# A change to a kernel

A Trainium2 kernel in Tile. Each change is traced through the code before it is run; then its result is given, and at the end why.

## The inputs

From the reference program:

~~~python
D_MODEL = 1024
BATCH = 1
SEQ = 512
DEPTH = 1
CHUNK = 64
EPS = 1e-6
POOL_WINDOWS = (2, 4, 8, 16)
POOL_WIDTH = D_MODEL
POOL_GROUP = POOL_WIDTH // len(POOL_WINDOWS)
LRU_WIDTH = D_MODEL
LRU_BLOCKS = 16
LRU_BLOCK = LRU_WIDTH // LRU_BLOCKS
CONV_WIDTH = 4
LRU_C = 8.0
SB_HEADS = 8
SB_HEAD_DIM = 128
SB_WIDTH = SB_HEADS * SB_HEAD_DIM
Q_BLOCK = 128
N_BRANCH = 3
IN_COLS = POOL_WIDTH + LRU_WIDTH + 3 * SB_WIDTH + N_BRANCH * D_MODEL
D_FF = ((8 * D_MODEL + 3 * 256 - 1) // (3 * 256)) * 256
kernel_name = "hybrid_pool_rglru_stickbreak_block"
_drawn_inputs = setup_inputs
def setup_inputs(seed: int = 0) -> dict:
    key = jax.random.key(seed)
    ks = jax.random.split(key, 24)
    f32 = jnp.float32
    nrm = lambda k, shape, s: jax.random.normal(k, shape, f32) * s
    u = jax.random.uniform(ks[13], (DEPTH, LRU_WIDTH), f32, minval=0.9, maxval=0.999)
    p = u ** (1.0 / LRU_C)
    lru_lambda = jnp.log(p) - jnp.log1p(-p)
    return {
        "x": nrm(ks[0], (BATCH, SEQ, D_MODEL), 1.0),
        "norm_mix": 1.0 + nrm(ks[1], (DEPTH, D_MODEL), 0.02),
        "w_in": nrm(ks[2], (DEPTH, D_MODEL, IN_COLS), D_MODEL ** -0.5),
        "b_gate": nrm(ks[3], (DEPTH, N_BRANCH * D_MODEL), 0.01),
        "w_pool": nrm(ks[4], (DEPTH, len(POOL_WINDOWS), POOL_GROUP, POOL_GROUP), POOL_GROUP ** -0.5),
        "pool_scale": 1.0 + nrm(ks[5], (DEPTH, POOL_WIDTH), 0.1),
        "conv_w": nrm(ks[6], (DEPTH, CONV_WIDTH, LRU_WIDTH), CONV_WIDTH ** -0.5),
        "conv_b": nrm(ks[7], (DEPTH, LRU_WIDTH), 0.01),
        "w_rg": nrm(ks[8], (DEPTH, LRU_BLOCKS, LRU_BLOCK, LRU_BLOCK), LRU_BLOCK ** -0.5),
        "b_rg": nrm(ks[9], (DEPTH, LRU_WIDTH), 0.01),
        "w_ig": nrm(ks[10], (DEPTH, LRU_BLOCKS, LRU_BLOCK, LRU_BLOCK), LRU_BLOCK ** -0.5),
        "b_ig": nrm(ks[11], (DEPTH, LRU_WIDTH), 0.01),
        "lru_lambda": lru_lambda,
        "q_norm": 1.0 + nrm(ks[14], (DEPTH, SB_HEAD_DIM), 0.02),
        "k_norm": 1.0 + nrm(ks[15], (DEPTH, SB_HEAD_DIM), 0.02),
        "w_branch": nrm(ks[16], (DEPTH, N_BRANCH, D_MODEL, D_MODEL), D_MODEL ** -0.5),
        "w_out": nrm(ks[17], (DEPTH, D_MODEL, D_MODEL), D_MODEL ** -0.5),
        "norm_ffn": 1.0 + nrm(ks[18], (DEPTH, D_MODEL), 0.02),
        "w_ffn_gate": nrm(ks[19], (DEPTH, D_MODEL, D_FF), D_MODEL ** -0.5),
        "w_ffn_up": nrm(ks[20], (DEPTH, D_MODEL, D_FF), D_MODEL ** -0.5),
        "w_ffn_down": nrm(ks[21], (DEPTH, D_FF, D_MODEL), D_FF ** -0.5),
    }
def setup_inputs(seed=0):
    import zlib
    import numpy as np
    out = dict(_drawn_inputs(seed))
    spreads = {}
    factors = {'norm_mix': 3.849,
     'b_gate': 8.0,
     'b_rg': 56.405,
     'b_ig': 48.043,
     'q_norm': 8.0,
     'k_norm': 8.0,
     'norm_ffn': 4.571,
     'conv_b': 6.204}
    for name, (base, spread) in spreads.items():
        noise = np.random.default_rng([zlib.crc32(name.encode()), seed]).standard_normal(out[name].shape)
        drawn = base * np.exp(spread * noise) if base else spread * noise
        out[name] = __import__('jax').numpy.asarray(drawn.astype(out[name].dtype))
    for name, factor in factors.items():
        out[name] = (out[name] * factor).astype(out[name].dtype)
    return out
~~~

## The kernel

This version passes the check below. Parts that the changes do not touch are left out, as marked.

~~~python
from contextlib import ExitStack
import concourse.bass as bass
import concourse.tile as tile
from concourse import mybir
from concourse.masks import make_identity
from concourse._compat import with_exitstack
F32 = mybir.dt.float32
F32R = mybir.dt.float32r
BF16 = mybir.dt.bfloat16
AF = mybir.ActivationFunctionType
ALU = mybir.AluOpType
AX = mybir.AxisListType
PSUM = bass.MemoryType.PSUM
P = 128
S = 512
D = 1024
KT = D // P
NS = S // P
DFF = 2816
NF = DFF // P
EPS = 1e-6
# ... lines 22 to 24 left out
VEC_SIZES = [
    ("norm_mix", 8), ("b_gate", 24), ("pool_scale", 8), ("conv_w", 32), ("conv_b", 8),
    ("b_rg", 8), ("b_ig", 8), ("lru_lambda", 8), ("q_norm", 1), ("k_norm", 1), ("norm_ffn", 8),
]
VOFF = {}
_o = 0
for _n, _s in VEC_SIZES:
    VOFF[_n] = _o
    _o += _s
NV = _o
ZSEG = {3: (0, 512), 0: (512, 128), 2: (640, 384), 1: (1024, 256)}
ZW = 1280
WTSEG = {0: (0, 0, 4), 1: (512, 1, 3), 3: (896, 2, 2), 2: (1152, 2, 2)}
WTW = 1408
@with_exitstack
def layer_kernel(ctx: ExitStack, tc: tile.TileContext, x, xt, vecs, w_in, w_pool, w_rg, w_ig,
                 w_branch, w_out, w_fg, w_fu, w_fd, out):
    nc = tc.nc
    act = nc.scalar.activation
    dve = nc.vector
    cst = ctx.enter_context(tc.tile_pool(name="cst", bufs=1))
    wp = ctx.enter_context(tc.tile_pool(name="wp", bufs=3))
    mp = ctx.enter_context(tc.tile_pool(name="mp", bufs=8))
    specs = []
    def cols(ap, k0, nk, c0, nc_):
        return ap[k0 * P:(k0 + nk) * P, c0:c0 + nc_].rearrange("(k p) c -> p k c", p=P)
    def add_chunk256(key, ap, c0):
        specs.append((key + (0,), cols(ap, 0, 4, c0, 256), 4, 256))
        specs.append((key + (1,), cols(ap, 4, 4, c0, 256), 4, 256))
    def add_qkv(g):
        for t in range(3):
            add_chunk256(("qkv", g, t), w_in, 2048 + t * 1024 + g * 256)
    def add_gate(br, c):
# ... lines 58 to 68 stand in the diff
        add_gate(1, c)
        add_branch(1, c)
    add_qkv(1)
    for c in range(2, 4):
        add_gate(1, c)
# ... lines 74 to 83 stand in the diff
        add_chunk256(("fg", c), w_fg, c * 256)
        add_chunk256(("fu", c), w_fu, c * 256)
    for e in range(2):
        for k in range(NF // 2):
            specs.append((("fd", e, k), cols(w_fd, 2 * k, 2, e * 512, 512), 2, 512))
    ready = {}
    state = {"i": 0}
    def load_split(src, shape, name, hl_alloc, dma_only=False):
        raw = wp.tile(shape, F32, tag="raw", name="raw" + name)
        nc.sync.dma_start(raw, src)
        hi, lo = hl_alloc(name)
        def split():
            act(hi, raw, AF.Copy)
            dve.tensor_tensor(lo, raw, hi.bitcast(F32), ALU.subtract)
        if dma_only:
            return hi, lo, split
        split()
        return hi, lo
    def emit_next():
        i = state["i"]
        if i >= len(specs):
            return
        key, src, a, b = specs[i]
        state["i"] = i + 1
        ready[key] = load_split(src, [P, a, b], str(i), lambda n: (
            wp.tile([P, a, b], F32R, tag="whi", name="whi" + n),
            wp.tile([P, a, b], F32R, tag="wlo", name="wlo" + n)))
    def weights(*key):
        while key not in ready:
            emit_next()
        while len(ready) < 3 and state["i"] < len(specs):
            emit_next()
        return ready.pop(key)
    def mm3(ps, lh, ll, rh, rl, start, stop):
        nc.tensor.matmul(ps, lh, rh, start=start, stop=False)
        nc.tensor.matmul(ps, lh, rl, start=False, stop=False)
        nc.tensor.matmul(ps, ll, rh, start=False, stop=stop)
    vt = cst.tile([P, NV], F32, tag="vt", name="vt")
    nc.sync.dma_start(vt, vecs)
    def vcol(name, i=0):
        o = VOFF[name] + i
        return vt[:, o:o + 1]
    idn = cst.tile([P, P], F32, tag="idn", name="idn")
    make_identity(nc, idn)
    ones = cst.tile([P, P], F32, tag="ones", name="ones")
    nc.gpsimd.memset(ones, 1.0)
    def rsqrt(y, ms, n, sfx):
        t = cst.tile([P, n], F32, tag="rsq" + sfx, name="rsq" + sfx)
        act(t, ms, AF.Ln)
        act(t, t, AF.Exp, scale=-0.5)
        dve.tensor_tensor(y, t, t, ALU.mult)
        dve.tensor_tensor(y, y, ms, ALU.mult)
# ... lines 136 to 157 stand in the diff
            hl = slot_r(f"hl{k}")
            gcol = vcol("norm_mix", k)
# ... lines 160 to 170 stand in the diff
        make_identity(nc, idb)
        mask = cst.tile([P, P], BF16, tag="mask", name="mask")
        nc.gpsimd.memset(mask, 0.0)
        nc.gpsimd.affine_select(out=mask, in_=mask, compare_op=ALU.is_gt, fill=NEG, base=0,
                                pattern=[[-1, P]], channel_multiplier=1)
        invpos = cst.tile([P, 16], F32, tag="invpos", name="invpos")
        for i in range(16):
            nc.gpsimd.memset(invpos[:, i:i + 1], 1.0 / (i + 1))
        wth = ap1.tile([P, WTW], F32R, tag="wth", name="wth")
        wtl = ap1.tile([P, WTW], F32R, tag="wtl", name="wtl")
        zpad = slice(WTSEG[3][0], WTSEG[3][0] + P)
        nc.gpsimd.memset(wth[:, zpad].bitcast(F32), 0.0)
        nc.gpsimd.memset(wtl[:, zpad].bitcast(F32), 0.0)
        rx16 = cst.tile([P, 16], F32, tag="rx16", name="rx16")
        rx2 = cst.tile([P, 16], F32, tag="rx2", name="rx2")
# ... lines 186 to 200 stand in the diff
                dg = slot(f"dg{s}")
                dve.tensor_scalar(dg[:, 0:P], idn, rx[:, s:s + 1], None, ALU.mult)
                nc.tensor.matmul(ps[:, s * P:(s + 1) * P], ones, dg[:, 0:P], start=True, stop=True)
            dve.tensor_copy(rb, ps)
            for t in range(2):
                for j in range(2):
                    dve.tensor_copy(rx16.rearrange("p (t s j) -> p t s j", t=2, j=2)[:, t, :, j], rx)
            dve.tensor_tensor(rx2, rx16, rx16, ALU.mult)
            dve.tensor_scalar(rx2, rx2, 1.0 / HD, None, ALU.mult)
        qg = cst.tile([P, 1], F32, tag="qg", name="qg")
        dve.tensor_scalar(qg, vcol("q_norm"), QSCALE, None, ALU.mult)
        lam = vt[:, VOFF["lru_lambda"]:VOFF["lru_lambda"] + 8]
        lt = [cst.tile([P, 8], F32, tag=f"lt{i}", name=f"lt{i}") for i in range(5)]
        nlam, eb, ex, s2, acc = lt
        dve.tensor_scalar(nlam, lam, -1.0, None, ALU.mult)
        dve.tensor_tensor(ex, nlam, lam, ALU.min)
        nc.gpsimd.memset(eb, 2.718281828459045)
        nc.gpsimd.tensor_tensor(ex, eb, ex, ALU.pow)
        dve.tensor_scalar(s2, ex, 2.0, None, ALU.add)
        dve.reciprocal(s2, s2)
        dve.tensor_tensor(ex, ex, s2, ALU.mult)
        dve.tensor_tensor(s2, ex, ex, ALU.mult)
        dve.tensor_scalar(acc, s2, 1.0 / 17, 1.0 / 15, ALU.mult, ALU.add)
        for n in (13, 11, 9, 7, 5, 3, 1):
            dve.tensor_tensor(acc, acc, s2, ALU.mult)
            dve.tensor_scalar(acc, acc, 1.0 / n, None, ALU.add)
        dve.tensor_tensor(acc, acc, ex, ALU.mult)
        dve.tensor_scalar(nlam, nlam, 0.0, 0.5, ALU.max, ALU.mult)
        dve.tensor_tensor(acc, acc, nlam, ALU.add)
        cpos = cst.tile([P, 8], F32, tag="cpos", name="cpos")
# ... lines 231 to 254 stand in the diff
            for half in range(2):
                wh, wl = weights(*key, half)
                for h in range(2):
                    for s in (2 * h, 2 * h + 1):
                        ts_ = slice(s * P, (s + 1) * P)
                        for kk in range(4):
                            k = 4 * half + kk
                            mm3(pss[h][:, s % 2, :], ht[k][0][:, ts_], ht[k][1][:, ts_],
                                wh[:, kk, :], wl[:, kk, :], k == 0 and s % 2 == 0,
                                k == KT - 1 and s % 2 == 1)
                    tick(nticks)
            return pss
        ypool = []
        pool_p = {}
        pool_w = {}
        def load_pool_weights(h):
            raw = wp.tile([P, 4, 256], F32, tag="raw", name=f"rawp{h}")
            nc.sync.dma_start(raw, w_pool[2 * h:2 * h + 2].rearrange("g (k p) c -> p (g k) c", p=P))
            hi = ap1.tile([P, 4, 256], F32R, tag="lhr", name=f"wph{h}", bufs=1)
            lo = ap1.tile([P, 4, 256], F32R, tag="llr", name=f"wpl{h}", bufs=1)
# ... lines 275 to 291 stand in the diff
                dve.tensor_copy(nxt[:, 0:sh], prev[:, 0:sh])
                dve.tensor_tensor(nxt[:, sh:], prev[:, sh:], prev[:, 0:S - sh], ALU.add)
                prev = nxt
                sh *= 2
            dve.scalar_tensor_tensor(prev[:, 0:w - 1], prev[:, 0:w - 1], float(w),
                                     invpos[:, 0:w - 1], ALU.mult, ALU.mult)
            dve.scalar_tensor_tensor(u, prev, 1.0 / w, u, ALU.mult, ALU.subtract)
            ph = slot_r(f"ph{g}{j}")
            pl = slot_r(f"pl{g}{j}")
            act(ph, u, AF.Copy)
            dve.tensor_tensor(pl, u, ph.bitcast(F32), ALU.subtract)
            pool_p.setdefault(g, []).append((ph, pl))
        def pool_back(g, j):
            wh, wl = pool_w[g // 2]
            hl = pool_p[g]
            ps = paux.tile([P, S], F32, tag="aux", name=f"pps{g}{j}")
            for kk in range(2):
                k = 2 * (g % 2) + kk
                cs = slice(j * P, (j + 1) * P)
                mm3(ps, wh[:, k, cs], wl[:, k, cs], hl[kk][0], hl[kk][1], kk == 0, kk == 1)
            yh = slot_r(f"yph{g}{j}")
            yl = slot_r(f"ypl{g}{j}")
            sc = vcol("pool_scale", 2 * g + j)
# ... lines 315 to 333 stand in the diff
                gt = slot(f"gt{br}{c}{j}")
                dve.tensor_tensor(gt, pss[j], rb, ALU.mult)
# ... lines 336 to 366 stand in the diff
                dve.scalar_tensor_tensor(xc[:, d:], u[:, 0:S - d], vcol("conv_w", 8 * (3 - d) + ct),
                                         xc[:, d:], ALU.mult, ALU.add)
            xh = slot_r(f"xch{ct}")
            xl = slot_r(f"xcl{ct}")
            act(xh, xc, AF.Copy)
            dve.tensor_tensor(xl, xc, xh.bitcast(F32), ALU.subtract)
            lru[ct] = [xc, xh, xl]
        def lru_gates(ct):
            xc, xh, xl = lru[ct]
            res = []
            for (hi, lo), bn, nm in ((lw[0], "b_rg", "r"), (lw[1], "b_ig", "i")):
                ps = paux.tile([P, S], F32, tag="aux", name=f"lg{nm}{ct}")
                mm3(ps, hi[:, ct, :], lo[:, ct, :], xh, xl, True, True)
                t = slot(f"lt{nm}{ct}")
                act(t, ps, AF.Sigmoid, bias=vcol(bn, ct))
                res.append(t)
            r, ig = res
            dve.tensor_tensor(ig, ig, xc, ALU.mult)
            lru[ct] = [r, ig]
        def lru_tanh(cts):
            for ct in cts:
                t = slot(f"th{ct}")
                act(t, lru[ct][0], AF.Tanh, scale=cpos[:, ct:ct + 1])
                lru[ct].append(t)
        def lru_exp(cts):
            for ct in cts:
                r = lru[ct][0]
                act(r, r, AF.Exp, scale=cneg[:, ct:ct + 1])
        def lru_sqrt(cts):
            for ct in cts:
                s_ = slot(f"sq{ct}")
                act(s_, lru[ct][2], AF.Sqrt)
                lru[ct].append(s_)
        ylru = {}
        def lru_scan(ct):
            e, ix, t, s_ = lru.pop(ct)
            dve.scalar_tensor_tensor(t, e, 1.0, t, ALU.add, ALU.mult)
            dve.tensor_scalar(t, t, -1.0, 1.0, ALU.mult, ALU.add)
            dve.scalar_tensor_tensor(s_, t, 1.0, s_, ALU.add, ALU.mult)
            dve.tensor_tensor(s_, s_, ix, ALU.mult)
# ... lines 407 to 434 stand in the diff
            rs = ap1.tile([P, 16], F32, tag="ars", name=f"ars{g}", bufs=2)
            for t in range(2):
                pss = tok_chunk(("qkv", g, t), nticks)
                for h in range(2):
                    act(qk[:, t, 2 * h:2 * h + 2, :], pss[h], AF.Copy)
                    sq = slot(f"sq{g}{t}{h}")
                    act(sq, pss[h].rearrange("p a b -> p (a b)"), AF.Square)
                    dve.tensor_reduce(ssq[:, 8 * t + 4 * h:8 * t + 4 * h + 4],
                                      sq.rearrange("p (a b) -> p a b", b=HD), AX.X, ALU.add)
            dve.tensor_tensor(ssq, ssq, rx2, ALU.mult)
            dve.tensor_scalar(ssq, ssq, EPS, None, ALU.add)
            rsqrt(rs, ssq, 16, f"q{g}")
            dve.tensor_tensor(rs, rs, rx16, ALU.mult)
            pss = tok_chunk(("qkv", g, 2), nticks)
            v = []
            for h in range(2):
                vh = slot_r(f"v{g}{h}h")
                vl = slot_r(f"v{g}{h}l")
                for i in range(2):
                    rc = rx[:, 2 * h + i:2 * h + i + 1]
                    c = slice(256 * i, 256 * i + 256)
                    act(vh[:, c], pss[h][:, i, :], AF.Copy, scale=rc)
                    dve.scalar_tensor_tensor(vl[:, c], pss[h][:, i, :], rc, vh[:, c].bitcast(F32),
                                             ALU.mult, ALU.subtract)
                v.append((vh, vl))
            return qk, v, rs
        def head_tasks(g, j, qk, v, rs):
            h = 2 * g + j
            st = {}
            def scale():
                for t in range(2):
                    blk = qk[:, t, :, j * HD:(j + 1) * HD]
                    r = rs.rearrange("p (t s j) -> p t s j", t=2, j=2)[:, t, :, j:j + 1]
                    dve.tensor_tensor(blk, blk, r.to_broadcast([P, NS, HD]), ALU.mult)
            def trans():
                for t, gcol in ((0, qg), (1, vcol("k_norm"))):
                    pt = paux.tile([P, S], F32, tag="aux", name=f"pq{h}{t}")
                    for s in range(NS):
                        nc.tensor.transpose(pt[:, s * P:(s + 1) * P],
                                            qk[:, t, s, j * HD:(j + 1) * HD], idn)
                    a = slot_r(f"qkh{h}{t}")
                    b = slot_r(f"qkl{h}{t}")
                    act(a, pt, AF.Copy, scale=gcol)
                    dve.scalar_tensor_tensor(b, pt, gcol, a.bitcast(F32), ALU.mult, ALU.subtract)
                    st[t] = (a, b)
            def scores():
# ... lines 481 to 483 left out
                for i in (3, 0, 2, 1):
                    c0, n = ZSEG[i]
                    ii = slice(i * P, (i + 1) * P)
                    w = max(n, 256)
                    mm3(z[:, c0:c0 + w], qh[:, ii], ql[:, ii], kh[:, 0:w], kl[:, 0:w], True, False)
                    nc.tensor.matmul(z[:, c0 + n - P:c0 + n], idb, mask, start=False, stop=True)
                A = ap1.tile([P, ZW], F32, tag="A", name=f"A{h}", bufs=2)
                zz = z[:, 0:ZW]
                act(A, zz, AF.Abs)
                act(A, A, AF.Exp, scale=-1.0)
                act(A, A, AF.Ln, bias=1.0)
                dve.scalar_tensor_tensor(A, zz, 0.0, A, ALU.max, ALU.add)
                for c0, n in ZSEG.values():
                    seg = A[:, c0:c0 + n][:, ::-1]
                    dve.tensor_tensor_scan(seg, ones[:, 0:1].to_broadcast([P, n]), seg, 0.0,
                                           ALU.mult, ALU.add)
                dve.tensor_tensor(A, zz, A, ALU.subtract)
                st["A"] = A
            def expw():
                A = st["A"]
                act(A, A, AF.Exp)
            def wtrans():
                A = st["A"]
                for c0, blocks in ((0, [(i, 0) for i in range(4)]),
                                   (512, [(i, 1) for i in range(1, 4)]),
                                   (1024, [(3, 3), (2, 2), (3, 2)])):
                    pt = paux.tile([P, S], F32, tag="aux", name=f"pw{h}_{c0}")
                    for n, (i, k) in enumerate(blocks):
                        zc = ZSEG[i][0] + k * P
                        nc.tensor.transpose(pt[:, n * P:(n + 1) * P], A[:, zc:zc + P], idn)
                    n = len(blocks) * P
                    act(wth[:, c0:c0 + n], pt[:, 0:n], AF.Copy)
                    dve.tensor_tensor(wtl[:, c0:c0 + n], pt[:, 0:n], wth[:, c0:c0 + n].bitcast(F32),
                                      ALU.subtract)
            def yout():
                ps = paux.tile([P, S], F32, tag="aux", name=f"py{h}")
                for n, k in enumerate((0, 1, 2, 3)):
                    c0, q0, nq = WTSEG[k]
                    vh, vl = v[k // 2]
# ... lines 523 to 531 stand in the diff
            nop = lambda: None
            bg.extend([a[0], a[1], b[0], a[2], b[1], nop, nop, a[3], nop, a[4], b[2], a[5],
                       nop, nop, b[3], nop, b[4], nop, b[5]])
        def gate_branch(br, cs):
            for c in cs:
                gts = gate_evac(br, c, chan_chunk(("gate", br, c), ht, 1))
                merge(br, c, chan_chunk(("br", br, c), ylru_hl, 1), gts)
        queue_attention(0, *qkv_group(0, 1))
        ylru_hl = [split_hl(ylru.pop(ct), f"yl{ct}") for ct in range(KT)]
        gate_branch(1, (0, 1))
# ... lines 542 to 594 stand in the diff
                t = mp.tile([P, S], F32, tag="m", name=f"x1{s}{e}")
                dve.tensor_tensor(t, ps, xr, ALU.add)
                x1[s][e] = t
                xn = scratch(f"xn{s}{e}")
                act(xn, t, AF.Square, accum_out=ssq2[:, s, e:e + 1])
                x1n[s, e] = xn
            c = slice(s, s + 1)
            dve.tensor_tensor(ms2[:, c], ssq2[:, s, 0:1], ssq2[:, s, 1:2], ALU.add)
            dve.tensor_scalar(ms2[:, c], ms2[:, c], 1.0 / D, EPS, ALU.mult, ALU.add)
            rsqrt(rs2[:, c], ms2[:, c], 1, f"b{s}")
            for e in range(2):
                dve.tensor_scalar(x1n[s, e], x1[s][e], rs2[:, c], None, ALU.mult)
        def h2_half(hf):
            hs = slice(256 * hf, 256 * hf + 256)
            for kp in range(KT // 2):
                pt = pp.tile([P, 2, 256], F32, tag="mm", name=f"pt2_{hf}{kp}")
                for i in range(2):
                    k = 2 * kp + i
                    for s in (2 * hf, 2 * hf + 1):
                        nc.tensor.transpose(pt[:, i, (s % 2) * P:(s % 2 + 1) * P],
                                            x1n[s, k // 4][:, (k % 4) * P:(k % 4 + 1) * P], idn)
                for i in range(2):
                    k = 2 * kp + i
                    gcol = vcol("norm_ffn", k)
                    hh, hl = h2[k]
                    act(hh[:, hs], pt[:, i, :], AF.Copy, scale=gcol)
                    dve.scalar_tensor_tensor(hl[:, hs], pt[:, i, :], gcol, hh[:, hs].bitcast(F32),
                                             ALU.mult, ALU.subtract)
        for s in range(NS):
            out_proj(s)
# ... lines 625 to 631 stand in the diff
                    ts_ = slice(s * P, (s + 1) * P)
                    for kk in range(2):
                        k = 2 * kc + kk
                        mm3(pss[s], lhs[k][0][:, ts_], lhs[k][1][:, ts_], wh[:, kk, :], wl[:, kk, :],
                            k == 0, k == nk - 1)
            for s in range(NS):
                finish(e, s, pss[s])
        acts = []
# ... lines 640 to 646 stand in the diff
                    hs = slice(256 * hf, 256 * hf + 256) if split else slice(0, S)
                    for half in range(2):
                        if hf == 0:
                            ww[half] = weights(nm, c, half)
                        wh, wl = ww[half]
                        for j in range(2):
                            cs = slice(j * P, (j + 1) * P)
                            for kk in range(4):
                                k = 4 * half + kk
                                mm3(pss[nm][j][:, hs], wh[:, kk, cs], wl[:, kk, cs],
                                    h2[k][0][:, hs], h2[k][1][:, hs], k == 0, k == KT - 1)
                    if split and hf == 0:
                        h2_half(1)
            for j in range(2):
                sg = scratch(f"sg{c}{j}")
                act(sg, pss["fg"][j], AF.Silu)
                dve.tensor_tensor(sg, sg, pss["fu"][j], ALU.mult)
                h = slot_r(f"ah{c}{j}")
                l = slot_r(f"al{c}{j}")
                act(h, sg, AF.Copy)
                dve.tensor_tensor(l, sg, h.bitcast(F32), ALU.subtract)
                acts.append((h, l))
        def finish_out(e, s, ps):
            o = scratch(f"o{e}{s}")
            dve.tensor_tensor(o, ps, x1[s][e], ALU.add)
            nc.sync.dma_start(out[s * P:(s + 1) * P, e * 512:(e + 1) * 512], o)
        for e in range(2):
            tok_proj("fd", e, NF, acts, finish_out)
_INS = ["x", "xt", "vecs", "w_in", "w_pool", "w_rg", "w_ig", "w_branch", "w_out",
        "w_ffn_gate", "w_ffn_up", "w_ffn_down"]
def kernel(**inputs):
    import numpy as _np
# ... lines 679 to 683 left out
    lay = {n: inputs[n][0] for n in _INS if n not in ("xt", "vecs")}
    lay["xt"] = inputs["x"][0].T
    lay["vecs"] = _np.concatenate([inputs[n].reshape(-1, P) for n, _ in VEC_SIZES]).T
    arrays, args = {}, []
    for name in _INS:
        a = _np.ascontiguousarray(lay[name])
        arrays[f"in_{name}_dram"] = a
        args.append(nc.dram_tensor(f"in_{name}_dram", a.shape, _mybir.dt.from_np(a.dtype),
                                   kind="ExternalInput").ap())
    o = nc.dram_tensor("out_0_dram", (1, S, D), F32, kind="ExternalOutput").ap()
# ... lines 694 to 697 left out
~~~

## The check

Each version is built for the chip and then run in the instruction-level simulator with its race detector on. The run must end, and the outputs must be finite and agree with the reference within bounds. A version can fail by a data race, a semaphore race, a deadlock, NaN or inf, wrong values, a read of memory that it has not written, or a refusal by the build. The simulator fills memory that was never written with NaN and refuses most reads of bytes that still belong to an earlier tile. Tile gives a tile its slot at its first write; tiles of one tag take their slots in the order in which the code first writes them, while other ready work may be reordered; a deadlock over slots is found when the kernel is built.

## Change 1, to the kernel above

~~~diff
--- before.py
+++ after.py
@@ -58,11 +58,22 @@
         add_chunk256(("gate", br, c), w_in, 5120 + br * 1024 + c * 256)
     def add_branch(br, c):
         add_chunk256(("br", br, c), w_branch[br], c * 256)
-    for g in range(4):
+    def add_pool(g):
         add_chunk256(("pool", g), w_in, g * 256)
-    for c in range(4):
+    def add_lru(c):
         add_chunk256(("lru", c), w_in, 1024 + c * 256)
-        add_gate(0, c)
+    add_pool(0)
+    add_pool(1)
+    add_gate(0, 0)
+    add_pool(2)
+    add_gate(0, 1)
+    add_pool(3)
+    add_gate(0, 2)
+    add_lru(0)
+    add_branch(0, 0)
+    add_gate(0, 3)
+    for c in range(1, 4):
+        add_lru(c)
         add_branch(0, c)
     add_qkv(0)
     for c in range(2):
@@ -74,10 +85,9 @@
         add_branch(1, c)
     add_qkv(2)
     add_gate(2, 0)
-    add_gate(2, 1)
     add_qkv(3)
-    add_gate(2, 2)
-    add_gate(2, 3)
+    for c in range(1, 4):
+        add_gate(2, c)
     for c in range(4):
         add_branch(2, c)
     for c in range(NF // 2):
@@ -136,22 +146,55 @@
         dve.tensor_scalar(y, y, -0.5, 1.5, ALU.mult, ALU.add)
         dve.tensor_tensor(y, y, t, ALU.mult)
     merged = []
+    sp = ctx.enter_context(tc.tile_pool(name="sp", bufs=52))
+    pmm = ctx.enter_context(tc.tile_pool(name="pmm", bufs=3, space=PSUM))
+    def slot(name, dt=F32):
+        return sp.tile([P, S], dt, tag="s", name=name)
+    def slot_r(name):
+        return slot(name, F32R)
+    def split_hl(src, nm):
+        h = slot_r(nm + "h")
+        l = slot_r(nm + "l")
+        act(h, src, AF.Copy)
+        dve.tensor_tensor(l, src, h.bitcast(F32), ALU.subtract)
+        return h, l
+    bg = []
+    def tick(n=1):
+        for _ in range(n):
+            if bg:
+                bg.pop(0)()
+    def chan_chunk(key, rhs, nticks=0):
+        pss = [pmm.tile([P, S], F32, tag="mm", name="ps_" + "_".join(map(str, key)) + f"_{j}")
+               for j in range(2)]
+        for half in range(2):
+            wh, wl = weights(*key, half)
+            for j in range(2):
+                for kk in range(4):
+                    k = 4 * half + kk
+                    cs = slice(j * P, (j + 1) * P)
+                    mm3(pss[j], wh[:, kk, cs], wl[:, kk, cs], rhs[k][0], rhs[k][1],
+                        k == 0, k == KT - 1)
+                tick(nticks)
+        return pss
+    def merge(br, c, pss, gts):
+        for j in range(2):
+            if br == 0:
+                m = mp.tile([P, S], F32, tag="m", name=f"m{c}{j}")
+                dve.tensor_tensor(m, pss[j], gts[j], ALU.mult)
+                merged.append(m)
+            else:
+                m = merged[2 * c + j]
+                dve.tensor_tensor(gts[j], pss[j], gts[j], ALU.mult)
+                dve.tensor_tensor(m, m, gts[j], ALU.add)
     with ExitStack() as mix:
-        sp = mix.enter_context(tc.tile_pool(name="sp", bufs=52))
         ap1 = mix.enter_context(tc.tile_pool(name="ap1", bufs=1))
-        pmm = mix.enter_context(tc.tile_pool(name="pmm", bufs=3, space=PSUM))
         pz = mix.enter_context(tc.tile_pool(name="pz", bufs=1, space=PSUM))
         paux = mix.enter_context(tc.tile_pool(name="paux", bufs=2, space=PSUM))
-        def slot(name, dt=F32):
-            return sp.tile([P, S], dt, tag="s", name=name)
-        def slot_r(name):
-            return slot(name, F32R)
+        xta = ap1.tile([P, 4, S], F32, tag="qk", name="xta", bufs=1)
+        xtb = [ap1.tile([P, 2, S], F32, tag="A", name=f"xtb{i}", bufs=2) for i in range(2)]
+        xts = [xta[:, k, :] for k in range(4)] + [xtb[k // 2][:, k % 2, :] for k in range(4)]
         def load_xt(k):
-            t = slot(f"xt{k}")
-            nc.sync.dma_start(t, xt[k * P:(k + 1) * P, :])
-            return t
-        emit_next()
-        xts = [load_xt(k) for k in range(4)]
+            nc.sync.dma_start(xts[k], xt[k * P:(k + 1) * P, :])
         ht = []
         def make_h(k):
             hh = slot_r(f"hh{k}")
@@ -160,11 +203,13 @@
             act(hh, xts[k], AF.Copy, scale=gcol)
             dve.scalar_tensor_tensor(hl, xts[k], gcol, hh.bitcast(F32), ALU.mult, ALU.subtract)
             ht.append((hh, hl))
+        emit_next()
         for k in range(4):
+            load_xt(k)
             make_h(k)
         emit_next()
-        xts += [load_xt(k) for k in range(4, KT)]
         for k in range(4, KT):
+            load_xt(k)
             make_h(k)
         emit_next()
         idb = cst.tile([P, P], BF16, tag="idb", name="idb")
@@ -186,15 +231,14 @@
         rx = cst.tile([P, NS], F32, tag="rx", name="rx")
         rb = ap1.tile([P, S], F32, tag="rb", name="rb")
         def input_rms():
-            ssq = cst.tile([P, NS, 2], F32, tag="ssqa", name="ssqa")
+            ssq = cst.tile([P, NS], F32, tag="ssqa", name="ssqa")
             ms = cst.tile([P, NS], F32, tag="msa", name="msa")
-            for s in range(NS):
-                for j in range(2):
-                    t = slot(f"x{s}{j}")
-                    nc.sync.dma_start(t, x[s * P:(s + 1) * P, j * 512:(j + 1) * 512])
-                    act(t, t, AF.Square, accum_out=ssq[:, s, j:j + 1])
-            dve.tensor_tensor(ms, ssq[:, :, 0], ssq[:, :, 1], ALU.add)
-            dve.tensor_scalar(ms, ms, 1.0 / D, EPS, ALU.mult, ALU.add)
+            xa = ap1.tile([P, 2, D], F32, tag="qk", name="xa", bufs=1)
+            xb = [ap1.tile([P, D], F32, tag="A", name=f"xb{i}", bufs=2) for i in range(2)]
+            for s, t in enumerate([xa[:, 0, :], xa[:, 1, :], xb[0], xb[1]]):
+                nc.sync.dma_start(t, x[s * P:(s + 1) * P, :])
+                act(t, t, AF.Square, accum_out=ssq[:, s:s + 1])
+            dve.tensor_scalar(ms, ssq, 1.0 / D, EPS, ALU.mult, ALU.add)
             rsqrt(rx, ms, NS, "a")
             ps = paux.tile([P, S], F32, tag="aux", name="rbps")
             for s in range(NS):
@@ -231,24 +275,6 @@
         cneg = cst.tile([P, 8], F32, tag="cneg", name="cneg")
         dve.tensor_scalar(cpos, acc, 8.0, None, ALU.mult)
         dve.tensor_scalar(cneg, acc, -16.0, None, ALU.mult)
-        bg = []
-        def tick(n=1):
-            for _ in range(n):
-                if bg:
-                    bg.pop(0)()
-        def chan_chunk(key, rhs, nticks=0):
-            pss = [pmm.tile([P, S], F32, tag="mm", name="ps_" + "_".join(map(str, key)) + f"_{j}")
-                   for j in range(2)]
-            for half in range(2):
-                wh, wl = weights(*key, half)
-                for j in range(2):
-                    for kk in range(4):
-                        k = 4 * half + kk
-                        cs = slice(j * P, (j + 1) * P)
-                        mm3(pss[j], wh[:, kk, cs], wl[:, kk, cs], rhs[k][0], rhs[k][1],
-                            k == 0, k == KT - 1)
-                    tick(nticks)
-            return pss
         def tok_chunk(key, nticks=0):
             pss = [pmm.tile([P, 2, 256], F32, tag="mm", name="ps_" + "_".join(map(str, key)) + f"_{j}")
                    for j in range(2)]
@@ -275,17 +301,13 @@
             act(hi, raw, AF.Copy)
             dve.tensor_tensor(lo, raw, hi.bitcast(F32), ALU.subtract)
             pool_w[h] = (hi, lo)
-        def evac_u(ps, name, early=False):
+        def evac_u(ps, name):
             u = slot(name)
-            if early:
-                act(u, ps, AF.Copy)
-                return u
-            dve.tensor_tensor(u, ps, rb, ALU.mult)
+            act(u, ps, AF.Copy)
             return u
-        def pool_mean(g, j, u, early):
+        def pool_mean(g, j, u):
             w = 2 << g
-            if early:
-                dve.tensor_tensor(u, u, rb, ALU.mult)
+            dve.tensor_tensor(u, u, rb, ALU.mult)
             prev, sh = u, 1
             while sh < w:
                 nxt = slot(f"pw{g}{j}{sh}")
@@ -315,19 +337,13 @@
             act(yh, ps, AF.Copy, scale=sc)
             dve.scalar_tensor_tensor(yl, ps, sc, yh.bitcast(F32), ALU.mult, ALU.subtract)
             ypool.append((yh, yl))
-        for g in range(4):
-            early = g < 2
+        def pool_chunk(g):
             pss = chan_chunk(("pool", g), ht, 1)
-            us = [evac_u(pss[j], f"up{g}{j}", early) for j in range(2)]
-            if g == 0:
-                load_pool_weights(0)
-                input_rms()
-            if g == 2:
-                load_pool_weights(1)
+            us = [evac_u(pss[j], f"up{g}{j}") for j in range(2)]
             for j in range(2):
-                bg.append(lambda g=g, j=j, u=us[j], early=early: pool_mean(g, j, u, early))
+                bg.append(lambda j=j, u=us[j]: pool_mean(g, j, u))
             for j in range(2):
-                bg.append(lambda g=g, j=j: pool_back(g, j))
+                bg.append(lambda j=j: pool_back(g, j))
         def gate_evac(br, c, pss):
             gts = []
             for j in range(2):
@@ -336,31 +352,23 @@
                 act(gt, gt, AF.Sigmoid, bias=vcol("b_gate", 8 * br + 2 * c + j))
                 gts.append(gt)
             return gts
-        def merge(br, c, pss, gts):
-            for j in range(2):
-                if br == 0:
-                    m = mp.tile([P, S], F32, tag="m", name=f"m{c}{j}")
-                    dve.tensor_tensor(m, pss[j], gts[j], ALU.mult)
-                    merged.append(m)
-                else:
-                    m = merged[2 * c + j]
-                    dve.tensor_tensor(gts[j], pss[j], gts[j], ALU.mult)
-                    dve.tensor_tensor(m, m, gts[j], ALU.add)
         lw = []
-        for nm, src in (("r", w_rg), ("i", w_ig)):
-            raw = wp.tile([P, 8, P], F32, tag="raw", name="rawl" + nm)
-            nc.gpsimd.memset(raw, 0.0)
-            bd = src.rearrange("(t two) i j -> two i t j", two=2)
-            for two in range(2):
-                q = slice(64 * two, 64 * two + 64)
-                nc.sync.dma_start(raw[q, :, q], bd[two])
-            hi = ap1.tile([P, 8, P], F32R, tag="lh" + nm, name="lh" + nm)
-            lo = ap1.tile([P, 8, P], F32R, tag="ll" + nm, name="ll" + nm)
-            act(hi, raw, AF.Copy)
-            dve.tensor_tensor(lo, raw, hi.bitcast(F32), ALU.subtract)
-            lw.append((hi, lo))
+        def load_lru_weights():
+            for nm, src in (("r", w_rg), ("i", w_ig)):
+                raw = wp.tile([P, 8, P], F32, tag="raw", name="rawl" + nm)
+                nc.gpsimd.memset(raw, 0.0)
+                bd = src.rearrange("(t two) i j -> two i t j", two=2)
+                for two in range(2):
+                    q = slice(64 * two, 64 * two + 64)
+                    nc.sync.dma_start(raw[q, :, q], bd[two])
+                hi = ap1.tile([P, 8, P], F32R, tag="lh" + nm, name="lh" + nm)
+                lo = ap1.tile([P, 8, P], F32R, tag="ll" + nm, name="ll" + nm)
+                act(hi, raw, AF.Copy)
+                dve.tensor_tensor(lo, raw, hi.bitcast(F32), ALU.subtract)
+                lw.append((hi, lo))
         lru = {}
         def lru_conv(ct, u):
+            dve.tensor_tensor(u, u, rb, ALU.mult)
             xc = slot(f"xc{ct}")
             dve.tensor_scalar(xc, u, vcol("conv_w", 24 + ct), vcol("conv_b", ct), ALU.mult, ALU.add)
             for d in range(1, 4):
@@ -407,28 +415,42 @@
             h = slot(f"h{ct}")
             dve.tensor_tensor_scan(h, t, s_, 0.0, ALU.mult, ALU.add)
             ylru[ct] = h
-        def split_hl(src, nm):
-            h = slot_r(nm + "h")
-            l = slot_r(nm + "l")
-            act(h, src, AF.Copy)
-            dve.tensor_tensor(l, src, h.bitcast(F32), ALU.subtract)
-            return h, l
-        for c in range(4):
+        def lru_chunk(c):
             pss = chan_chunk(("lru", c), ht, 1)
             for j in range(2):
                 u = evac_u(pss[j], f"lu{c}{j}")
                 bg.append(lambda ct=2 * c + j, u=u: lru_conv(ct, u))
             for j in range(2):
                 bg.append(lambda ct=2 * c + j: lru_gates(ct))
-            if c % 2 == 1:
-                cts = list(range(2 * c - 2, 2 * c + 2))
-                for f in (lru_tanh, lru_exp, lru_sqrt):
-                    bg.append(lambda f=f, cts=cts: f(cts))
-                for ct in cts:
-                    bg.append(lambda ct=ct: lru_scan(ct))
-            gts = gate_evac(0, c, chan_chunk(("gate", 0, c), ht, 1))
-            merge(0, c, chan_chunk(("br", 0, c), ypool, 1), gts)
+            cts = (2 * c, 2 * c + 1)
+            for f in (lru_tanh, lru_exp, lru_sqrt):
+                bg.append(lambda f=f: f(cts))
+            for ct in cts:
+                bg.append(lambda ct=ct: lru_scan(ct))
+        g0 = {}
+        def gate0(c):
+            g0[c] = gate_evac(0, c, chan_chunk(("gate", 0, c), ht, 1))
+        def branch0(c):
+            merge(0, c, chan_chunk(("br", 0, c), ypool, 1), g0.pop(c))
+        pool_chunk(0)
+        load_pool_weights(0)
+        input_rms()
+        pool_chunk(1)
+        gate0(0)
+        bg.append(lambda: load_pool_weights(1))
+        pool_chunk(2)
+        gate0(1)
+        pool_chunk(3)
+        bg.append(load_lru_weights)
+        gate0(2)
+        lru_chunk(0)
+        branch0(0)
+        gate0(3)
+        for c in range(1, 4):
+            lru_chunk(c)
+            branch0(c)
         ysb = {}
+        ysb_hl = {}
         def qkv_group(g, nticks):
             qk = ap1.tile([P, 2, NS, 256], F32, tag="qk", name=f"qk{g}", bufs=1)
             ssq = ap1.tile([P, 16], F32, tag="assq", name=f"assq{g}", bufs=2)
@@ -523,9 +545,12 @@
                     vs = slice((k % 2) * 256 + j * HD, (k % 2) * 256 + (j + 1) * HD)
                     ws = slice(c0, c0 + nq * P)
                     mm3(ps[:, q0 * P:], vh[:, vs], vl[:, vs], wth[:, ws], wtl[:, ws], n == 0, n == 3)
-                y = slot(f"ysb{h}")
-                dve.tensor_copy(y, ps)
-                ysb[h] = y
+                if g < 2:
+                    y = slot(f"ysb{h}")
+                    dve.tensor_copy(y, ps)
+                    ysb[h] = y
+                else:
+                    ysb_hl[h] = split_hl(ps, f"ys{h}")
             return scale, trans, scores, expw, wtrans, yout
         def queue_attention(g, *qkv):
             a, b = head_tasks(g, 0, *qkv), head_tasks(g, 1, *qkv)
@@ -542,53 +567,49 @@
         queue_attention(1, *qkv_group(1, 1))
         gate_branch(1, (2, 3))
         queue_attention(2, *qkv_group(2, 1))
-        g2 = [gate_evac(2, c, chan_chunk(("gate", 2, c), ht, 1)) for c in range(2)]
+        def gate2(c, n=1):
+            return gate_evac(2, c, chan_chunk(("gate", 2, c), ht, n))
+        g2 = [gate2(0)]
         queue_attention(3, *qkv_group(3, 1))
-        g2 += [gate_evac(2, c, chan_chunk(("gate", 2, c), ht, 3)) for c in range(2, 4)]
+        for h in range(4):
+            bg.append(lambda h=h: ysb_hl.update({h: split_hl(ysb.pop(h), f"ys{h}")}))
+        g2 += [gate2(1), gate2(2, 2), gate2(3, 3)]
         tick(len(bg))
-        ysb_hl = [split_hl(ysb.pop(h), f"ys{h}") for h in range(KT)]
-        for c in range(4):
-            merge(2, c, chan_chunk(("br", 2, c), ysb_hl), g2[c])
+    mt = []
+    wo = {}
+    def load_out(e):
+        for kp in range(4):
+            raw = wp.tile([P, 2, 512], F32, tag="raw", name=f"rawo{e}{kp}")
+            nc.sync.dma_start(raw, cols(w_out, 2 * kp, 2, e * 512, 512))
+            for i in range(2):
+                wo[e, 2 * kp + i] = split_hl(raw[:, i, :], f"wo{e}{kp}{i}")
+    for c in range(4):
+        merge(2, c, chan_chunk(("br", 2, c), ysb_hl), g2[c])
+        for j in range(2):
+            mt.append(split_hl(merged[2 * c + j], f"mt{c}{j}"))
+        if c == 1:
+            load_out(0)
+    load_out(1)
     with ExitStack() as ffn:
-        sp = ffn.enter_context(tc.tile_pool(name="fp", bufs=65))
+        hp = ffn.enter_context(tc.tile_pool(name="hp", bufs=16))
         tp = ffn.enter_context(tc.tile_pool(name="tp", bufs=6))
-        pp = ffn.enter_context(tc.tile_pool(name="pp", bufs=8, space=PSUM))
-        def slot_r(name):
-            return sp.tile([P, S], F32R, tag="s", name=name)
+        pp = ffn.enter_context(tc.tile_pool(name="pp", bufs=5, space=PSUM))
         def scratch(name):
             return tp.tile([P, S], F32, tag="t", name=name)
-        def slot(name):
-            return sp.tile([P, S], F32, tag="s", name=name)
-        mt = []
-        for c in range(KT):
-            h = slot_r(f"mth{c}")
-            l = slot_r(f"mtl{c}")
-            act(h, merged[c], AF.Copy)
-            dve.tensor_tensor(l, merged[c], h.bitcast(F32), ALU.subtract)
-            mt.append((h, l))
-        wo = {}
-        for e in range(2):
-            for kp in range(4):
-                raw = wp.tile([P, 2, 512], F32, tag="raw", name=f"rawo{e}{kp}")
-                nc.sync.dma_start(raw, cols(w_out, 2 * kp, 2, e * 512, 512))
-                for i in range(2):
-                    h = slot_r(f"woh{e}{kp}{i}")
-                    l = slot_r(f"wol{e}{kp}{i}")
-                    act(h, raw[:, i, :], AF.Copy)
-                    dve.tensor_tensor(l, raw[:, i, :], h.bitcast(F32), ALU.subtract)
-                    wo[e, 2 * kp + i] = (h, l)
+        def h2_tile(name):
+            return hp.tile([P, S], F32R, tag="h", name=name)
         x1 = [[None, None] for _ in range(NS)]
         ssq2 = cst.tile([P, NS, 2], F32, tag="ssqb", name="ssqb")
         ms2 = cst.tile([P, NS], F32, tag="msb", name="msb")
         rs2 = cst.tile([P, NS], F32, tag="rsb", name="rsb")
-        h2 = [(slot_r(f"h2h{k}"), slot_r(f"h2l{k}")) for k in range(KT)]
+        h2 = [(h2_tile(f"h2h{k}"), h2_tile(f"h2l{k}")) for k in range(KT)]
         x1n = {}
         def out_proj(s):
             ts_ = slice(s * P, (s + 1) * P)
             for e in range(2):
                 xr = scratch(f"xr{s}{e}")
                 nc.sync.dma_start(xr, x[ts_, e * 512:(e + 1) * 512])
-                ps = pp.tile([P, S], F32, tag="mm", name=f"po{s}{e}")
+                ps = pmm.tile([P, S], F32, tag="mm", name=f"po{s}{e}")
                 for k in range(KT):
                     wh, wl = wo[e, k]
                     mm3(ps, mt[k][0][:, ts_], mt[k][1][:, ts_], wh, wl, k == 0, k == KT - 1)
@@ -625,7 +646,8 @@
             if s == 2:
                 h2_half(0)
         def tok_proj(key, e, nk, lhs, finish):
-            pss = [pp.tile([P, S], F32, tag="mm", name=f"po_{key}{e}{s}") for s in range(NS)]
+            pss = [(pmm if e == 1 and s < 3 else pp).tile([P, S], F32, tag="mm", name=f"po_{key}{e}{s}")
+                   for s in range(NS)]
             for kc in range(nk // 2):
                 wh, wl = weights(key, e, kc)
                 for s in range(NS):
@@ -640,7 +662,8 @@
         for c in range(NF // 2):
             pss = {}
             for nm in ("fg", "fu"):
-                pss[nm] = [pp.tile([P, S], F32, tag="mm", name=f"p{nm}{c}{j}") for j in range(2)]
+                pss[nm] = [(pmm if nm == "fg" else pp).tile([P, S], F32, tag="mm", name=f"p{nm}{c}{j}")
+                           for j in range(2)]
                 split = c == 0 and nm == "fg"
                 ww = {}
                 for hf in range(2 if split else 1):
~~~

### Trace

1. The diff in order.
 - Specs: the emission order of the pool, lru, gate and branch weights changes; qkv(3) moves ahead of gate(2,1).
 - Pools: `sp` (52 × 2 KiB) and `pmm` (3 banks) move to `ctx`. `slot`, `split_hl`, `bg`, `chan_chunk` and `merge` move up.
 - `xt` and `x` land in tags "qk" and "A" instead of `sp`; `ssqa` becomes [P, NS].
 - `evac_u` always copies unscaled; `pool_mean` and `lru_conv` multiply by `rb`.
 - The pool, gate, lru and branch chunks are reordered; the weight loads for pool half 1 and for lru become background tasks.
 - Heads 4 to 7 split straight from PSUM into `ysb_hl`; heads 0 to 3 are split by tasks.
 - Tail: branch 2, `mt` and `wo` move ahead of the FFN pools and into `sp`. `hp` holds 16 tiles, `pp` drops to 5 banks, and `pmm` takes part of the FFN.

2. Does consumption match specs order? Calls: pool 0, pool 1, gate 0, pool 2, gate 1, pool 3, gate 2, lru 0, br 0, gate 3, then lru/br 1 to 3. Specs give the same sequence. Later: qkv2, gate(2,0), qkv3, gate(2,1..3), br 2, then fg; again the same. `ready` never holds more than three sets, and, apart from the split first `fg` chunk, a fourth `whi` waits only on matmuls already in the code. Order agrees.

3. Shapes in borrowed tags. `xta` is 4×512×4 = 8192 B, equal to qk's 2×4×256×4. `xtb` and `xb` are 4096 B in a 5120 B "A" slot; `xa` is 8192 B. First writes follow xta, xa, qk0 and xtb, xb, A0, and the last readers of each (`make_h`, the Square) stand in the code before the next writer. `xts[4..7]` index `xtb[k // 2][:, k % 2, :]` over k 0 to 3, which is right.

4. Is `rb` written before it is read? `pool_chunk(0)` runs its four ticks on an empty `bg`, then queues mean, mean, back, back. `load_pool_weights(0)` and `input_rms()` follow, and only `pool_chunk(1)` pops those means. `evac_u` itself no longer touches `rb`. `accum_out=ssq[:, s:s+1]` now sums a whole 1024-wide row, so the removed pair addition is not needed. The scaling occurs exactly once: in `pool_mean`, and as the first line of `lru_conv`.

5. Tag "lhr"/"llr", one buffer: wph0, wph1, then the lru r weights. Backs of g=1 pop in `gate0(0)`; `load_pool_weights(1)` is queued after, and pops at the first tick of `pool_chunk(2)`. Backs of g=2 pop in `gate0(1)`. For g=3, `gate0(2)` pops four; `load_lru_weights` pops at the first tick of `lru_chunk(0)`, after the last reader of wph1. `lru_gates` first pops in `branch0(0)`, so `lw` is filled. `ypool` has eight pairs by then. Closures bind `g` and `c` as function parameters, so no late binding shifts them.

6. Can `sp` exceed 52 slots in the lru phase? Base is ht 16 + ypool 16 = 32, plus g0.
 - First trip: 32 + 6 gates + 2 u = 40; convolutions and gates peak near 46; after `branch0(0)` 40 remain. `gate0(3)` runs tanh, exp, sqrt, scan, peaking at 45 and ending at 43 with its gates.
 - Middle: `lru_chunk(1)` ends at 42; in `branch0(1)` the gates peak at 48, and 42 remain after the merge.
 - Last: `lru_chunk(3)` runs gates, tanh, exp, sqrt, then two u, reaching 48; the first scan in `branch0(3)` makes 49, and releases four.
 The peak is 49 of 52. Seven tasks remain, and `qkv_group(0, 1)` has twelve ticks, so `ylru` is full at its pop.

7. Does the single "qk" buffer deadlock with one gate chunk fewer? `queue_attention(2)` queues 19. `gate2(0)` pops a0, a1, b0, a2. The first tok_chunk of qkv(3) pops b1, nop, nop, a3 before the first write of qk3. b1 is the last reader of qk2, so its reader precedes the write. Twelve ticks leave b4, nop, b5, which precede group 3's tasks, so `wth` and "A" keep their order.

8. Late attention slots: ht 16, ysb 4, ysb_hl of head 4 2, v 8, g2 2 = 32. Later `qkh`/`qkl` add up to 8; at the end at most ht 16 + ysb_hl 16 + g2 8 = 40. Ticks are 4 + 8 + 12 = 24 of 26 and `tick(len(bg))` drains the rest, so all of `ysb_hl` exists before branch 2. `split_hl(ps, ...)` has one PSUM input on each engine and writes SBUF, which the Trainium skill's PSUM page permits for ScalarE and VectorE.

9. Tail slots: ysb_hl 16 + remaining g2 4 + mt 8 + wo(0) 16 = 44; with mt complete 48; wo(1) follows the last branch matmul that frees ysb_hl, giving 16 + 32 = 48. `acts` needs 44, and mt and wo are released after `out_proj(3)`, earlier in the code. The merged tiles are last read by their splits before `x1` takes their `mp` slots.

10. PSUM: mix holds `pmm` 3 and `paux` 2 with `pz` as before. FFN is 3 + 5 = 8 banks. At c=0, `fg` holds two `pmm` banks while `h2_half(1)` rotates through `pp`, where nothing is held. `tok_proj` e=0 takes four `pp`; e=1 takes three `pmm` and the fifth `pp`. No allocation waits on a later reader. Scratch: `out_proj(2)` holds four x1n, one xn and one xr, six of six; the second xr and xn each follow the add that frees the previous xr, which closes it.

11. SBUF bytes. FFN: sp 106496 + wp 36864 + mp 16384 + hp 32768 + tp 12288 = 204800. Mix: the first three are 159744; ap1 is 8192 + 10240 + 11264 + 2048 + 16384 + about 256 = 48384, in all 208128. `cst`: vt 488, idn and ones 1024, idb and mask 512, and small tiles, roughly 3 KiB. Both stay under the about 208 KiB usable by the Trainium skill's SBUF page; the mix sum does not grow, as ssqa only shrinks.

12. Nothing found fails. The riskiest new access is sharing 52 slots through the lru phase and the tail; it closes by the 49-slot peak and by `load_out(1)` standing after the last branch 2 chunk. The forecast is a pass, with residual risk in lines left out.

Verdict before the run: it passes the check (chance of passing: 88 in 100).

### Result

The version passed the check.

## Why change 1 passed

A near version deadlocked:

~~~text
DeadlockException: Deadlock detected!
Tile wph0_299 (needed by I-301, InstActivation from kernel.py::301) is waiting for a slot of tag 'lhr' of pool 'ap1' (bufs=1); all of that tag's slots are held by lhr_225.
Tile ps_gate_0_0_1_453 (needed by I-485, InstMatmult from kernel.py::128) is waiting for a slot of tag 'mm' of pool 'pmm' (bufs=3); all of that tag's slots are held by ps_gate_0_0_0_452, ps_pool_1_0_344, ps_pool_1_1_345.
Tile whi7_512 (needed by I-514, InstActivation from kernel.py::106) is waiting for a slot of tag 'whi' of pool 'wp' (bufs=3); all of that tag's slots are held by whi4_348, whi5_398, whi6_456.
[cut]
~~~

From that version to this one:

~~~diff
--- before.py
+++ after.py
@@ -354,16 +354,17 @@
             return gts
         lw = []
-        for nm, src in (("r", w_rg), ("i", w_ig)):
-            raw = wp.tile([P, 8, P], F32, tag="raw", name="rawl" + nm)
-            nc.gpsimd.memset(raw, 0.0)
-            bd = src.rearrange("(t two) i j -> two i t j", two=2)
-            for two in range(2):
-                q = slice(64 * two, 64 * two + 64)
-                nc.sync.dma_start(raw[q, :, q], bd[two])
-            hi = ap1.tile([P, 8, P], F32R, tag="lh" + nm, name="lh" + nm)
-            lo = ap1.tile([P, 8, P], F32R, tag="ll" + nm, name="ll" + nm)
-            act(hi, raw, AF.Copy)
-            dve.tensor_tensor(lo, raw, hi.bitcast(F32), ALU.subtract)
-            lw.append((hi, lo))
+        def load_lru_weights():
+            for nm, src in (("r", w_rg), ("i", w_ig)):
+                raw = wp.tile([P, 8, P], F32, tag="raw", name="rawl" + nm)
+                nc.gpsimd.memset(raw, 0.0)
+                bd = src.rearrange("(t two) i j -> two i t j", two=2)
+                for two in range(2):
+                    q = slice(64 * two, 64 * two + 64)
+                    nc.sync.dma_start(raw[q, :, q], bd[two])
+                hi = ap1.tile([P, 8, P], F32R, tag="lh" + nm, name="lh" + nm)
+                lo = ap1.tile([P, 8, P], F32R, tag="ll" + nm, name="ll" + nm)
+                act(hi, raw, AF.Copy)
+                dve.tensor_tensor(lo, raw, hi.bitcast(F32), ALU.subtract)
+                lw.append((hi, lo))
         lru = {}
         def lru_conv(ct, u):
@@ -441,4 +442,5 @@
         gate0(1)
         pool_chunk(3)
+        bg.append(load_lru_weights)
         gate0(2)
         lru_chunk(0)
~~~

The fragile place is tag `lhr` of `ap1`, one buffer, shared by `wph0`, `wph1` and the lru weights, because `tag="lh" + nm` with `nm` "r" spells `lhr`; `llr` is shared alike. Rule, from Tile's slot order and confirmed by the message: tiles of a tag get slots in the code's first-write order, and a slot returns only after the holder's last access, read or write.

In the old kernel the pool loop stood above the lru load. Change 1 moves the pool calls below it, so an inline load writes first. In the near version `lhr_225` therefore holds the slot, and `wph0_299` waits at I-301. The holder's readers are the `lru_gates` matmuls, which first pop in `branch0(0)`, after every `pool_back`; their `aux` tiles come, in that tag's order, after the ones that `pool_back` fills from `wph0` and `wph1`. That closes the cycle. The waits for `mm` and `whi` are likely consequences: the copies that empty `ps_pool_1_0_344` and `ps_pool_1_1_345` write tiles of tag `s` that come after those of `pool_back` for g=0, which wait on `wph0`.

Here `def load_lru_weights()` defers the writes, and `bg.append(load_lru_weights)` after `pool_chunk(3)` queues them behind the four pool tasks of g=3. `gate0(2)` pops those four; `lru_chunk(0)` pops the load, before `branch0(0)` needs `lw`. The near version has no program, so nothing reached a chip; this version on a chip is not run.

The trace in hindsight. The forecast was right. Step 5 decided it: it lists the order in `lhr`/`llr` and shows that the load pops after the last reader of `wph1`. Recounts of the lru phase (peak 49), the tail (44, 48) and the ticks (24 of 26) hold.

Step 8, "Later `qkh`/`qkl` add up to 8": each `trans` makes 4 and the order a1, b0, a2, b1 puts `scores` of the first head before the second `trans`, so in code order 4 are live and 8 is only a loose bound.

Step 11, "vt 488": the `VEC_SIZES` sum to 114, so 456 bytes. Its "roughly 3 KiB" for `cst` was a guess. The pass settles the doubts over slots and space in the build.

To carry over. When work is reordered or deferred around a one-buffer tag, list every tile that spells that tag, computed names included, in first-write order, and check that each holder's last access, read or write, does not depend on a later tile of the tag.
